# Compact per-head recurrent state in the RWKV scan, replacing the zero-padded block-diagonal pair layout

A Trainium2 kernel in Tile, reviewed for correctness before it was run.

## The reference

~~~python
import jax
import jax.numpy as jnp
from jax import lax
import numpy as np
D_MODEL = 2048
BATCH = 1
SEQ = 256
DEPTH = 2
GRID_W = 64
CTX_LEN = 256
MIX_WIDTH = D_MODEL
RET_WIDTH = D_MODEL // 4
RET_HEAD_DIM = 128
RET_HEADS = RET_WIDTH // RET_HEAD_DIM
RET_CHUNK = 128
RET_GN_EPS = 1e-5
MLA_WIDTH = D_MODEL // 2
MLA_V = 128
MLA_HEADS = MLA_WIDTH // MLA_V
MLA_NOPE = 128
MLA_ROPE = 64
Q_LORA = D_MODEL // 4
KV_LORA = D_MODEL // 8
ATTN_BLOCK = 128
ROPE_BASE = 10000.0
MLA_SCALE = (MLA_NOPE + MLA_ROPE) ** -0.5
RWKV_WIDTH = D_MODEL // 4
RWKV_HEAD = 64
RWKV_HEADS = RWKV_WIDTH // RWKV_HEAD
RWKV_LORA = 64
RWKV_FEAT = 3 * RWKV_WIDTH + 4 * RWKV_LORA
RWKV_GN_EPS = 64e-5
IN_WIDTHS = (RET_WIDTH, RET_WIDTH, RET_WIDTH, RET_WIDTH,
             Q_LORA, KV_LORA, MLA_ROPE, MLA_WIDTH,
             RWKV_FEAT, RWKV_WIDTH)
N_IN = sum(IN_WIDTHS)
ALPHA = (2 * DEPTH) ** 0.25
OUT_INIT = (8 * DEPTH) ** -0.25
LN_EPS = 1e-5
RMS_EPS = 1e-6
F32 = jnp.float32
kernel_name = 'hybrid_ret_mla_rwkv7_diffusion_block'
def split_cols(p, widths):
    out, start = [], 0
    for w in widths:
        out.append(p[..., start:start + w])
        start += w
    return out
def layer_norm(x, g, b, eps=LN_EPS):
    xf = x.astype(F32)
    mu = jnp.mean(xf, -1, keepdims=True)
    var = jnp.mean(jnp.square(xf - mu), -1, keepdims=True)
    return ((xf - mu) * lax.rsqrt(var + eps)).astype(x.dtype) * g + b
def rms_norm(x, g, eps=RMS_EPS):
    xf = x.astype(F32)
    return (xf * lax.rsqrt(jnp.mean(jnp.square(xf), -1, keepdims=True) + eps)).astype(x.dtype) * g
def head_group_norm(y, g, n_heads, eps):
    shp = y.shape
    yh = y.reshape(shp[:-1] + (n_heads, shp[-1] // n_heads)).astype(F32)
    mu = jnp.mean(yh, -1, keepdims=True)
    var = jnp.mean(jnp.square(yh - mu), -1, keepdims=True)
    return ((yh - mu) * lax.rsqrt(var + eps)).reshape(shp).astype(y.dtype) * g
def axial_rope(x, row, col):
    nf = MLA_ROPE // 4
    inv = ROPE_BASE ** (-jnp.arange(nf, dtype=F32) / nf)
    extra = (1,) * (x.ndim - 3)
    def rot(xh, pos):
        ang = pos.astype(F32)[:, None] * inv[None, :]
        ang = ang.reshape((ang.shape[0],) + extra + (nf,))
        cos, sin = jnp.cos(ang).astype(x.dtype), jnp.sin(ang).astype(x.dtype)
        x1, x2 = xh[..., :nf], xh[..., nf:]
        return jnp.concatenate([x1 * cos - x2 * sin, x2 * cos + x1 * sin], -1)
    half = MLA_ROPE // 2
    return jnp.concatenate([rot(x[..., :half], row), rot(x[..., half:], col)], -1)
def bidir_concat(a_ctx, a_lat):
    fwd = jnp.concatenate([a_ctx, a_lat], axis=1)
    bwd = jnp.concatenate([jnp.flip(a_ctx, 1), jnp.flip(a_lat, 1)], axis=1)
    return jnp.stack([fwd, bwd], 0)
def bidir_merge(y, n_ctx):
    y_ctx = y[0, :, :n_ctx] + jnp.flip(y[1, :, :n_ctx], 1)
    y_lat = y[0, :, n_ctx:] + jnp.flip(y[1, :, n_ctx:], 1)
    return y_ctx, y_lat
def centred_shift(p, mu):
    prev = jnp.pad(p[:, :-1], ((0, 0), (1, 0), (0, 0)))
    nxt = jnp.pad(p[:, 1:], ((0, 0), (0, 1), (0, 0)))
    return p + mu[0] * (prev - p) + mu[1] * (nxt - p)
def retention_bidir(q, k, v, decay_logit):
    out_dtype = q.dtype
    q, k, v = (t.astype(F32) for t in (q, k, v))
    n_dir, bsz, length, n_h, dh = q.shape
    C = RET_CHUNK
    nc = length // C
    k = k * dh ** -0.5
    q, k, v = (t.reshape(n_dir, bsz, nc, C, n_h, dh) for t in (q, k, v))
    log_g = jax.nn.log_sigmoid(decay_logit.astype(F32))
    i = jnp.arange(C, dtype=F32)
    rel = i[:, None] - i[None, :]
    dmask = jnp.where(rel >= 0, jnp.exp(jnp.maximum(rel, 0.0)[None, None] * log_g[:, :, None, None]), 0.0)
    s = jnp.einsum('dbnihe,dbnjhe->dbnhij', q, k) * dmask[:, None, None]
    intra = jnp.einsum('dbnhij,dbnjhe->dbnihe', s, v)
    zeta = jnp.exp((C - 1 - i)[None, :] * log_g[:, :, None])
    xi = jnp.exp((i + 1)[None, :] * log_g[:, :, None])
    u = jnp.einsum('dbnjhk,dhj,dbnjhv->ndbhkv', k, zeta, v)
    g_chunk = jnp.exp(C * log_g)[:, None, :, None, None]
    def step(state, u_n):
        return state * g_chunk + u_n, state
    _, s_prev = lax.scan(step, jnp.zeros(u.shape[1:], F32), u)
    cross = jnp.einsum('dbnihk,dhi,ndbhkv->dbnihv', q, xi, s_prev)
    return (intra + cross).reshape(n_dir, bsz, length, n_h * dh).astype(out_dtype)
def mla_attend(q_nope, q_rope, k_nope, k_rope, v):
    s = jnp.einsum('bqhd,bkhd->bhqk', q_nope, k_nope) + jnp.einsum('bqhr,bkr->bhqk', q_rope, k_rope)
    p = jax.nn.softmax(s.astype(F32) * MLA_SCALE, axis=-1).astype(v.dtype)
    return jnp.einsum('bhqk,bkhd->bqhd', p, v)
def rwkv7_bidir(r, k, v, w_lora, a_lora, w0, w2, a0, a2, k_k, k_a):
    out_dtype = r.dtype
    r, k, v, w_lora, a_lora = (t.astype(F32) for t in (r, k, v, w_lora, a_lora))
    n_dir, bsz, length, width = r.shape
    w_in_d = jnp.stack([w_lora[0, ..., :RWKV_LORA], w_lora[1, ..., RWKV_LORA:]])
    a_in_d = jnp.stack([a_lora[0, ..., :RWKV_LORA], a_lora[1, ..., RWKV_LORA:]])
    w_log = -jax.nn.softplus(-(w0[:, None, None] + jnp.einsum('dblr,drc->dblc', jnp.tanh(w_in_d), w2))) - 0.5
    decay = jnp.exp(-jnp.exp(w_log))
    a_rate = jax.nn.sigmoid(a0[:, None, None] + jnp.einsum('dblr,drc->dblc', a_in_d, a2))
    heads = lambda t: t.reshape(n_dir, bsz, length, RWKV_HEADS, RWKV_HEAD)
    kk = heads(k * k_k)
    kk = kk / jnp.maximum(jnp.sqrt(jnp.sum(jnp.square(kk), -1, keepdims=True)), 1e-12)
    k_eff = k * (1.0 + (a_rate - 1.0) * k_a)
    xs = tuple(jnp.moveaxis(t, 2, 0) for t in
               (heads(r), heads(decay), heads(k_eff), heads(v), -kk, kk * heads(a_rate)))
    def step(state, inp):
        r_t, w_t, k_t, v_t, a_t, b_t = inp
        sa = jnp.einsum('dbhvk,dbhk->dbhv', state, a_t)
        state = state * w_t[..., None, :] + sa[..., :, None] * b_t[..., None, :] + v_t[..., :, None] * k_t[..., None, :]
        return state, jnp.einsum('dbhvk,dbhk->dbhv', state, r_t)
    state0 = jnp.zeros((n_dir, bsz, RWKV_HEADS, RWKV_HEAD, RWKV_HEAD), F32)
    _, y = lax.scan(step, state0, xs)
    return jnp.moveaxis(y, 0, 2).reshape(n_dir, bsz, length, width).astype(out_dtype)
def mix_layer(x_lat, x_ctx, c, c_ctx, row, col, need_ctx, w_ada, b_ada, w_in, ret_decay_logit, ret_gn_g,
              mla_q_norm_g, mla_w_uq, mla_kv_norm_g, mla_w_ukv, rwkv_shift_mu, rwkv_w0, rwkv_w2, rwkv_a0,
              rwkv_a2, rwkv_k_k, rwkv_k_a, rwkv_r_k, rwkv_gn_g, w_out, ln_g, ln_b):
    bsz, n_lat = x_lat.shape[:2]
    n_ctx = x_ctx.shape[1]
    shift, scale, gate = jnp.split(jax.nn.silu(c) @ w_ada + b_ada, 3, axis=-1)
    shift_c, scale_c, gate_c = jnp.split(jax.nn.silu(c_ctx) @ w_ada + b_ada, 3, axis=-1)
    h_lat = x_lat * (1.0 + scale[:, None]) + shift[:, None]
    h_ctx = x_ctx * (1.0 + scale_c) + shift_c
    p_lat = split_cols(h_lat @ w_in, IN_WIDTHS)
    p_ctx = split_cols(h_ctx @ w_in, IN_WIDTHS)
    ret_seq = [bidir_concat(p_ctx[j], p_lat[j]).reshape(2, bsz, n_ctx + n_lat, RET_HEADS, RET_HEAD_DIM)
               for j in range(3)]
    ret_c, ret_l = bidir_merge(retention_bidir(ret_seq[0], ret_seq[1], ret_seq[2], ret_decay_logit), n_ctx)
    def ret_out(y, g):
        return head_group_norm(y, ret_gn_g, RET_HEADS, RET_GN_EPS) * jax.nn.silu(g)
    def q_heads(cq):
        q = (rms_norm(cq, mla_q_norm_g) @ mla_w_uq).reshape(cq.shape[:2] + (MLA_HEADS, MLA_NOPE + MLA_ROPE))
        return q[..., :MLA_NOPE], q[..., MLA_NOPE:]
    def kv_heads(ckv):
        kv = (rms_norm(ckv, mla_kv_norm_g) @ mla_w_ukv).reshape(ckv.shape[:2] + (MLA_HEADS, MLA_NOPE + MLA_V))
        return kv[..., :MLA_NOPE], kv[..., MLA_NOPE:]
    kn_c, v_c = kv_heads(p_ctx[5])
    kr_c = p_ctx[6]
    kn_l, v_l = kv_heads(p_lat[5])
    kr_l = axial_rope(p_lat[6], row, col)
    kn_all = jnp.concatenate([kn_c, kn_l], 1)
    kr_all = jnp.concatenate([kr_c, kr_l], 1)
    v_all = jnp.concatenate([v_c, v_l], 1)
    qn_l, qr_l = q_heads(p_lat[4])
    qr_l = axial_rope(qr_l, row, col)
    n_blk = n_lat // ATTN_BLOCK
    def to_blocks(t):
        return jnp.moveaxis(t.reshape((bsz, n_blk, ATTN_BLOCK) + t.shape[2:]), 1, 0)
    mla_l = lax.map(lambda qb: mla_attend(qb[0], qb[1], kn_all, kr_all, v_all), (to_blocks(qn_l), to_blocks(qr_l)))
    mla_l = jnp.moveaxis(mla_l, 0, 1).reshape(bsz, n_lat, MLA_WIDTH)
    feat_c = centred_shift(p_ctx[8], rwkv_shift_mu)
    feat_l = centred_shift(p_lat[8], rwkv_shift_mu)
    rw_seq = split_cols(bidir_concat(feat_c, feat_l), (RWKV_WIDTH,) * 3 + (2 * RWKV_LORA,) * 2)
    rw_c, rw_l = bidir_merge(rwkv7_bidir(rw_seq[0], rw_seq[1], rw_seq[2], rw_seq[3], rw_seq[4], rwkv_w0, rwkv_w2,
                                         rwkv_a0, rwkv_a2, rwkv_k_k, rwkv_k_a), n_ctx)
    def rwkv_out(y, feat, g):
        r_, k_, v_ = split_cols(feat, (RWKV_WIDTH,) * 3)
        shp = r_.shape[:-1] + (RWKV_HEADS, RWKV_HEAD)
        bonus = jnp.sum((r_ * k_).reshape(shp) * rwkv_r_k, -1, keepdims=True) * v_.reshape(shp)
        return (head_group_norm(y, rwkv_gn_g, RWKV_HEADS, RWKV_GN_EPS) + bonus.reshape(r_.shape)) * jax.nn.silu(g)
    def merge(ret_y, mla_y, rw_y, p, feat):
        return jnp.concatenate([ret_out(ret_y, p[3]), mla_y * jax.nn.silu(p[7]), rwkv_out(rw_y, feat, p[9])], -1) @ w_out
    x_lat_new = layer_norm(ALPHA * x_lat + gate[:, None] * merge(ret_l, mla_l, rw_l, p_lat, feat_l), ln_g, ln_b)
    if not need_ctx:
        return x_lat_new, x_ctx
    qn_c, qr_c = q_heads(p_ctx[4])
    mla_c = mla_attend(qn_c, qr_c, kn_c, kr_c, v_c).reshape(bsz, n_ctx, MLA_WIDTH)
    x_ctx_new = layer_norm(ALPHA * x_ctx + gate_c * merge(ret_c, mla_c, rw_c, p_ctx, feat_c), ln_g, ln_b)
    return x_lat_new, x_ctx_new
def setup_inputs(seed: int = 0) -> dict:
    key = jax.random.key(seed)
    ks = jax.random.split(key, 25)
    nrm = lambda k, shape: jax.random.normal(k, shape, F32)
    L = DEPTH
    gam = 1.0 - 2.0 ** (-5.0 - np.arange(RET_HEADS))
    ret_logit0 = jnp.asarray(np.log(gam / (1.0 - gam)), F32)
    return {
        'x': nrm(ks[0], (BATCH, SEQ, D_MODEL)),
        'c': nrm(ks[1], (BATCH, D_MODEL)),
        'ctx': nrm(ks[2], (BATCH, CTX_LEN, D_MODEL)),
        'c_ctx': nrm(ks[3], (D_MODEL,)),
        'w_ada': nrm(ks[4], (L, D_MODEL, 3 * D_MODEL)) * D_MODEL ** -0.5,
        'b_ada': 0.02 * nrm(ks[5], (L, 3 * D_MODEL)),
        'w_in': nrm(ks[6], (L, D_MODEL, N_IN)) * D_MODEL ** -0.5,
        'ret_decay_logit': ret_logit0 + 0.1 * nrm(ks[7], (L, 2, RET_HEADS)),
        'ret_gn_g': 1.0 + 0.02 * nrm(ks[8], (L, RET_WIDTH)),
        'mla_q_norm_g': 1.0 + 0.02 * nrm(ks[9], (L, Q_LORA)),
        'mla_w_uq': nrm(ks[10], (L, Q_LORA, MLA_HEADS * (MLA_NOPE + MLA_ROPE))) * Q_LORA ** -0.5,
        'mla_kv_norm_g': 1.0 + 0.02 * nrm(ks[11], (L, KV_LORA)),
        'mla_w_ukv': nrm(ks[12], (L, KV_LORA, MLA_HEADS * (MLA_NOPE + MLA_V))) * KV_LORA ** -0.5,
        'rwkv_shift_mu': jax.random.uniform(ks[13], (L, 2, RWKV_FEAT), F32, 0.0, 0.5),
        'rwkv_w0': jnp.linspace(-6.0, -1.0, RWKV_WIDTH, dtype=F32) + 0.1 * nrm(ks[14], (L, 2, RWKV_WIDTH)),
        'rwkv_w2': 0.5 * nrm(ks[15], (L, 2, RWKV_LORA, RWKV_WIDTH)) * RWKV_LORA ** -0.5,
        'rwkv_a0': 0.1 * nrm(ks[16], (L, 2, RWKV_WIDTH)),
        'rwkv_a2': 0.5 * nrm(ks[17], (L, 2, RWKV_LORA, RWKV_WIDTH)) * RWKV_LORA ** -0.5,
        'rwkv_k_k': 0.85 + 0.05 * nrm(ks[18], (L, RWKV_WIDTH)),
        'rwkv_k_a': 1.0 + 0.05 * nrm(ks[19], (L, RWKV_WIDTH)),
        'rwkv_r_k': 0.1 * nrm(ks[20], (L, RWKV_HEADS, RWKV_HEAD)),
        'rwkv_gn_g': 1.0 + 0.02 * nrm(ks[21], (L, RWKV_WIDTH)),
        'w_out': nrm(ks[22], (L, MIX_WIDTH, D_MODEL)) * MIX_WIDTH ** -0.5 * OUT_INIT,
        'ln_g': 1.0 + 0.02 * nrm(ks[23], (L, D_MODEL)),
        'ln_b': 0.02 * nrm(ks[24], (L, D_MODEL)),
    }
def reference(x, c, ctx, c_ctx, w_ada, b_ada, w_in, ret_decay_logit, ret_gn_g, mla_q_norm_g, mla_w_uq,
              mla_kv_norm_g, mla_w_ukv, rwkv_shift_mu, rwkv_w0, rwkv_w2, rwkv_a0, rwkv_a2, rwkv_k_k, rwkv_k_a,
              rwkv_r_k, rwkv_gn_g, w_out, ln_g, ln_b):
    n_lat = x.shape[1]
    rows = n_lat // GRID_W
    row = jnp.repeat(jnp.arange(rows, dtype=jnp.int32), GRID_W, total_repeat_length=rows * GRID_W)
    col = jnp.arange(rows * GRID_W, dtype=jnp.int32) % GRID_W
    x_lat, x_ctx = x, ctx
    for l in range(DEPTH):
        x_lat, x_ctx = mix_layer(
            x_lat, x_ctx, c, c_ctx, row, col, l < DEPTH - 1,
            w_ada[l], b_ada[l], w_in[l], ret_decay_logit[l], ret_gn_g[l], mla_q_norm_g[l], mla_w_uq[l],
            mla_kv_norm_g[l], mla_w_ukv[l], rwkv_shift_mu[l], rwkv_w0[l], rwkv_w2[l], rwkv_a0[l], rwkv_a2[l],
            rwkv_k_k[l], rwkv_k_a[l], rwkv_r_k[l], rwkv_gn_g[l], w_out[l], ln_g[l], ln_b[l])
    return x_lat
_drawn_inputs = setup_inputs
def setup_inputs(seed=0):
    import zlib
    import numpy as np
    out = dict(_drawn_inputs(seed))
    spreads = {}
    factors = {'b_ada': 3.993,
     'ret_gn_g': 8.0,
     'mla_q_norm_g': 8.0,
     'mla_kv_norm_g': 8.0,
     'rwkv_w2': 4.486,
     'rwkv_a0': 8.0,
     'rwkv_gn_g': 8.0}
    for name, (base, spread) in spreads.items():
        noise = np.random.default_rng([zlib.crc32(name.encode()), seed]).standard_normal(out[name].shape)
        drawn = base * np.exp(spread * noise) if base else spread * noise
        out[name] = jnp.asarray(drawn.astype(out[name].dtype))
    for name, factor in factors.items():
        out[name] = (out[name] * factor).astype(out[name].dtype)
    return out
~~~

## The kernel before

This version passed the check below.

Parts that the change does not touch are left out, as marked.

~~~python
import math
from contextlib import ExitStack
import numpy as np
import concourse.bass as bass
import concourse.tile as tile
from concourse import mybir
from concourse._compat import with_exitstack
F32 = mybir.dt.float32
BF16 = mybir.dt.bfloat16
F32R = mybir.dt.float32r
AF = mybir.ActivationFunctionType
ALU = mybir.AluOpType
AX = mybir.AxisListType
PSUM = bass.MemoryType.PSUM
DRAM = bass.MemoryType.DRAM
L = 2
D = 2048
KT = D // 128
T = 512
NCTX = 256
N_IN = 6208
ALPHA = (2 * L) ** 0.25
LN_EPS = 1e-5
RMS_EPS = 1e-6
RET_EPS = 1e-5
RW_EPS = 64e-5
MLA_SCALE = 192 ** -0.5
RET_SCALE = 128 ** -0.5
CDEC = math.exp(-0.5)
FILL = [
# ... lines 31 to 38 left out
NRAW = 9
HPO = 300
RP = True
NHI = 4
SUBE = ((1,), (1,))
GRAN = 3
MOVE = 0
YE = 10
DUTY = 0.9
RES = 5
YA = 4
CUT = 1
APRE = 1
BEFORE = (12, 0)
ADQ = 0.3
NLATE = 3
NADA = 1
XR = 2
START = ((0, 2), (2, 4), (4, 8), (8, 12), (12, 16))
NLN = 0
NORM = (0, 1, 2)
NK = 2
NSTG = 3
LAG = 1
C_RQ, C_RK, C_RV, C_RG = 0, 512, 1024, 1536
C_CQ, C_CKV, C_KR, C_MG = 2048, 2560, 2816, 2880
C_FEAT, C_WG = 3904, 5696
CST = {}
# ... lines 67 to 71 left out
NCST = _off
def shape_constants():
# ... lines 74 to 96 left out
    put("val", np.tile(np.array([[-CDEC / 2, CDEC / 2, RMS_EPS, -0.5, 0, 0, 0, 0]]), (128, 1)))
# ... lines 98 to 102 left out
PR = {}
# ... lines 104 to 108 left out
NPR = _off
KORDER = list(range(12, 16)) + list(range(4, 12)) + list(range(0, 4))
PRSRC = ("rwkv_w0", "rwkv_a0", "rwkv_k_k", "rwkv_k_a", "rwkv_r_k", "rwkv_gn_g", "mla_q_norm_g", "mla_kv_norm_g",
# ... lines 112 to 122 left out
def hybrid_kernel(ctx, tc, I, out, dbg=None, layers=L):
# ... lines 124 to 126 left out
    TT = nc.vector.tensor_tensor
    TS = nc.vector.tensor_scalar
    STT = nc.vector.scalar_tensor_tensor
# ... lines 130 to 134 left out
    cp = ctx.enter_context(tc.tile_pool(name="const", bufs=1))
    hp = ctx.enter_context(tc.tile_pool(name="hy", bufs=1))
    wp = ctx.enter_context(tc.tile_pool(name="w", bufs=3))
    stp = ctx.enter_context(tc.tile_pool(name="stg", bufs=NSTG))
    dr = ctx.enter_context(tc.tile_pool(name="scr", bufs=1, space=DRAM))
    pm = ctx.enter_context(tc.tile_pool(name="pmain", bufs=3, space=PSUM))
    psm = ctx.enter_context(tc.tile_pool(name="psm", bufs=4, space=PSUM))
    pa = ctx.enter_context(tc.tile_pool(name="pa", bufs=1, space=PSUM))
    def pbank(shape, name="sm"):
        return psm.tile(shape, F32, tag="sm", name=name)
    cst = cp.tile([128, CST["mkf"][0]], F32, name="cst")
    masks = cp.tile([128, 2, 128], BF16, name="masks")
# ... lines 147 to 153 left out
    scv = cp.tile([128, KT + 15, 2], F32, name="scv")
    adaT = [cp.tile([128, 48, 2], F32, name=f"adaT{l}") for l in range(L)]
    prm = cp.tile([128, 2 * KT + L * NPR], F32, name="prm")
# ... lines 157 to 159 left out
    dpr = [cp.tile([128, 48], F32, name=f"dpr{l}") for l in range(L)]
    with tc.tile_pool(name="ini", bufs=1) as ip:
        m32 = ip.tile([128, 256], F32, name="m32")
# ... lines 163 to 165 left out
        cth = ip.tile([128, 2, KT], F32, name="cth")
# ... lines 167 to 184 left out
    def ret_decay(mp, l):
        lg = cp.tile([128, 8], F32, name=f"lg{l}")
        nc.sync.dma_start(out=lg, in_=I["ret_decay_logit"][l].rearrange("d h -> (d h)").unsqueeze(0)
                            .to_broadcast([128, 8]))
        e, q, z2, s = (mp.tile([128, 8], F32, tag=f"lg{i}", name=f"lg{i}", bufs=1) for i in range(4))
# ... lines 190 to 210 left out
    def split(raw, pool, bufs, sub):
        hi = pool.tile([128, raw.shape[1], raw.shape[2]], F32R, tag="whi", name="whi", bufs=bufs)
        lo = pool.tile([128, raw.shape[1], raw.shape[2]], F32R, tag="wlo", name="wlo", bufs=bufs)
# ... lines 214 to 216 left out
    def stream(src, kn, cn, pool):
        h = 512 // cn
        res = []
        for i in range(0, kn, h):
            raw = pool.tile([128, h, cn], F32, tag="raw", name="raw", bufs=2)
# ... lines 222 to 242 left out
    def units():
        i = 0
        while True:
            def load(j, tag, bufs):
                src = pieces[j][0]
                loaded[j] = wp.tile([128, src.shape[1], src.shape[2]], F32, tag=tag, name=tag, bufs=bufs)
# ... lines 249 to 307 left out
    def mm3(ps, ah, al, bh, bl, first, last):
        mm(ps, lhsT=ah, rhs=bh, start=first, stop=False)
        mm(ps, lhsT=ah, rhs=bl, start=False, stop=False)
        mm(ps, lhsT=al, rhs=bh, start=False, stop=last)
    def split_act(dst_h, dst_l, src):
        act(out=dst_h, in_=src, func=AF.Copy)
# ... lines 314 to 316 left out
    def ada_part(ps):
        part = stp.tile([128, 512], F32, tag="stg", name="apart")
        copy_a(part[:, :ps.shape[1]], ps)
        return part
    def ada_end(l, f0, ps, part, n=4, which=None):
        for q in which or range(n):
            nc.tensor.transpose(ps[:, 128 * q:128 * q + 128], part[:, 128 * q:128 * q + 128], idn)
        if which and which[-1] < n - 1:
            return
        o = PR["bada"][0] + f0
        s4 = stp.tile([128, 4, 2], F32, tag="s4", name="s4", bufs=1)
        nc.vector.tensor_reduce(out=s4[:, :n], in_=ps[:, :128 * n].rearrange("p (q g u) -> p q u g", g=4, u=32)[:, :, 0:2],
                                axis=AX.X, op=ALU.add)
        TT(out=adaT[l][:, f0:f0 + n, :], in0=s4[:, :n],
           in1=prT[l][:, o:o + n].unsqueeze(2).to_broadcast([128, n, 2]), op=ALU.add)
    def ada_first(l, f0, n, xp):
        cn = 128 * n
        ps = pa.tile([128, 512], F32, tag="pa", name="adap", bufs=1)
        wv = I["w_ada"][l].rearrange("(k p) c -> p k c", p=128)
        h = 2048 // cn
        for kc in range(0, KT, h):
            raw = xp.tile([128, h, cn], F32, tag="xraw", name="xraw", bufs=4)
# ... lines 339 to 350 left out
    def ada_pieces(l, b):
        wv = I["w_ada"][l].rearrange("(k p) c -> p k c", p=128)
        st = {}
        def use(raw, k):
            if k == 0:
                flush("ada")
                st["ps"] = pa.tile([128, 512], F32, tag="pa", name="adap", bufs=1)
# ... lines 358 to 366 left out
    def sub_engine(l):
        return lambda k: (nc.vector, nc.gpsimd)[SUBE[l][k % len(SUBE[l])]]
    scr = {}
    for n, k in (("g", 16), ("cq", 4), ("ckv", 2), ("kr", 1), ("rq", 4), ("rk", 4), ("rv", 4), ("yr", 4), ("ya", 8), ("yw", 4)):
        for l in range(layers):
            scr[n, l] = dr.tile([k, 128, T], F32, name=f"s_{n}{l}")
    x1s = dr.tile([2, 128, D], F32, name="x1s")
    gates = [dr.tile([KT, 2, 128], F32, name=f"gates{l}") for l in range(layers)]
    state = {}
    def group(l, pairs, steps, sub, held=0, part=False):
        wv = I["w_in"][l].rearrange("(k p) c -> p k c", p=128)
        ps, acc = {}, {}
        def use(st, p, k0, cn):
            o = 0
            for i, (w, lat, ev) in enumerate(pairs[p][1]):
# ... lines 382 to 384 left out
                if k0 == k1:
                    shape = [128, T - a]
                    ps[p, i] = pbank(shape, "pmx") if p < held else pm.tile(shape, F32, tag="pm", name="pm")
                for q, (hi, lo) in enumerate(st):
                    k = k0 + q
                    H = state["H", l][k]
                    for n, (x, y) in enumerate(((hi, 0), (hi, 1), (lo, 0))):
                        mm(ps[p, i][:w], lhsT=x[:, o:o + w], rhs=H[y][:, a:], start=(k == k1 and n == 0),
                           stop=(k == k2 - 1 and n == 2))
                        if n < GRAN:
                            yield 0.11 if lat else 0.22
                    if not GRAN:
                        yield 0.33 if lat else 0.66
                if k == k2 - 1:
# ... lines 399 to 401 left out
                    elif k1 == 0:
                        acc[p, i] = state["part"].tile([128, T - a], F32, tag=f"ac{p}{i}", name="pacc", bufs=1)
# ... lines 404 to 419 left out
    def feat_specs(l, hf):
        last = l == L - 1
        specs = []
        for n in range(3):
            def ev(j, n=n):
                return lambda: ev_feat(l, 4 * n + 2 * hf + j, state["ft", l, hf][n][:, j])
            specs.append((C_FEAT + 512 * n + 256 * hf, [(128, last and n == 0, ev(j)) for j in range(2)]))
        return specs
    def spaced(x):
        return 4 * int(x) + int(4 * min(1.0, (x - int(x)) / DUTY))
    def plan():
        for l in range(layers):
            last = l == L - 1
            lora = [(C_FEAT + 1536, [(128, False, lambda l=l, j=j: ev_feat(l, 12 + j, state["lora", l][j], j == 0))
                                     for j in range(2)])]
            fA, fB = feat_specs(l, 0), feat_specs(l, 1)
            seq = []
            def proj(name, *pairs):
                for p in pairs:
                    seq.extend((name, pc) for pc in group(l, [p], [(0, KT)], sub_engine(l)))
            def tiles(name, n, w=128, lat=False, sc_=1.0):
                return [[(w, lat, lambda i=i + q, l=l: ev_scr(name, l, i, scale=sc_, w=w)) for q in range(min(2, n))]
                        for i in range(0, n, 2)]
# ... lines 443 to 453 left out
            proj("cq", *[(C_CQ + 256 * i, t) for i, t in enumerate(tiles("cq", 4, lat=last))])
            for nm, c, la, sc_ in (("rv", C_RV, False, 1.0), ("rk", C_RK, False, RET_SCALE), ("rq", C_RQ, last, 1.0)):
                proj("ret", *[(c + 256 * i, t) for i, t in enumerate(tiles(nm, 4, lat=la, sc_=sc_))])
            for n, i in enumerate(KORDER[::2]):
# ... lines 458 to 504 left out
    def new_H(k, name):
        return (hp.tile([128, T], F32R, tag=f"Hh{k}", name=name), hp.tile([128, T], F32R, tag=f"Hl{k}", name=name))
    def make_H(l, z, k, sca, sft):
        if isinstance(z, list):
            ps = pm.tile([128, T], F32, tag="pm", name="hT")
# ... lines 510 to 513 left out
        H = new_H(k, "H")
        state.setdefault(("H", l), {})[k] = H
        hf = stp.tile([128, T], F32, tag="stg", name="hf")
# ... lines 517 to 520 left out
    def ev_scr(name, l, i, lat=False, scale=1.0, w=128):
        def f(ps):
            n = ps.shape[1]
            s = stp.tile([128, T], F32, tag="stg", name="stg")
# ... lines 525 to 527 left out
    def ev_gate(l, i):
        def f(ps):
            n = ps.shape[1]
            t = stp.tile([128, T], F32, tag="stg", name="gth")
            s = stp.tile([128, T], F32, tag="stg", name="stg")
# ... lines 533 to 535 left out
        return f
    def ev_feat(l, i, dst, tanh=False):
        def f(ps):
            n = ps.shape[1]
# ... lines 540 to 550 left out
    def rwkv(rp, l, last):
        twl, al = state["lora", l]
        hs = lambda h: slice(64 * h, 64 * h + 64)
        v4 = lambda ap: ap.rearrange("p (c t) -> p c t", t=64)
        chain = lambda: tc.high_priority(offset=HPO)
        half, Z = {}, [None, None]
        def open_half(hf):
            run_to(f"lora{l}" if hf == 0 else f"fB{l}")
            kF = state["ft", l, hf][1]
            h = half[hf] = dict(kk=rp.tile([128, 2, T], F32, tag="kkF", name="kkF", bufs=1),
                                w2=rp.tile([128, 2, 256], F32, tag="w2t", name="w2t", bufs=1), sq=[])
# ... lines 562 to 564 left out
            for j in range(2):
                sq = rp.tile([128, T], F32, tag="tb", name="sq", bufs=6)
                act(out=sq, in_=kF[:, j], func=AF.Square, scale=prc(l, "kk", 2 * hf + j))
                h["sq"].append(sq)
        def key_norms(hf):
# ... lines 570 to 575 left out
            h["rn"] = rp.tile([128, 2, 4, 2], F32, tag="rn", name="rn", bufs=1)
            TS(out=h["rn"], in0=ss, scalar1=2.0, scalar2=1e-24, op0=ALU.mult, op1=ALU.max)
            nc.gpsimd.tensor_tensor(out=h["rn"], in0=h["rn"], in1=val(3).to_broadcast([128, 16]), op=ALU.pow)
        def unit_keys(hf, j):
            kF, h = state["ft", l, hf][1], half[hf]
            nr = pbank([128, T], "nr")
            for t in range(4):
                for p in range(2):
                    mm(nr[64 * p:64 * p + 64, 128 * t:128 * t + 128],
                       lhsT=h["rn"][:, j, t, p:p + 1].to_broadcast([128, 64]), rhs=idn, start=True, stop=True)
            STT(out=h["kk"][:, j], in0=kF[:, j], scalar=prc(l, "kk", 2 * hf + j), in1=nr, op0=ALU.mult,
                op1=ALU.mult)
        class Segment:
            def __init__(self, n):
                self.n, (self.hf, self.seg) = n, divmod(n, 2)
                self.need = not (last and self.seg == 0)
                self.NY = 128 if self.need else 64
                self.s0 = self.seg * NCTX
                self.sg = slice(self.s0, self.s0 + NCTX)
                self.c0 = 2 * self.hf
                self.F = state["ft", l, self.hf]
                self.AR, self.pC, self.bf = {}, {}, {}
        def prepare(S, d, j):
            rF, kF, vF = S.F
            h = half[S.hf]
            if d not in S.AR:
                S.AR[d] = rp.tile([128, 2, 4, 128], F32, tag="AR", name="AR", bufs=3)
                S.pC[d] = rp.tile([128, 2, 4], F32, tag="pC", name="pC", bufs=4)
            ar, pc, sg, c = S.AR[d], S.pC[d], S.sg, S.c0 + j
            fwd = (lambda ap: ap[:, ::-1]) if d else (lambda ap: ap)
            hp0 = 64 * d
# ... lines 607 to 610 left out
            th = rp.tile([128, 2, NCTX], F32, tag="tb", name="th", bufs=6)
            act(out=fwd(th[:, 0]), in_=z[:, 0], func=AF.Tanh, scale=0.5, bias=dpc(l, 14 + 4 * d + c))
            act(out=fwd(th[:, 1]), in_=z[:, 1], func=AF.Tanh, scale=0.5, bias=dpc(l, 22 + 4 * d + c))
            w = rp.tile([128, 2, 4, 65], F32, tag="w", name="w", bufs=2)
            nc.gpsimd.memset(w[:, :, :, 0], 0.0)
            thv = th[:, 0].rearrange("p (c t) -> p c t", t=64)
            act(out=w[:, 0, :, 1:65], in_=thv, func=AF.Exp, scale=-CDEC / 2, bias=val(0))
# ... lines 618 to 622 left out
            Px, Pi, Ri = w[:, 0, :, 0:64], w[:, 0, :, 1:65], w[:, 1, :, 1:65]
            nc.gpsimd.tensor_copy(out=pc[:, j], in_=w[:, 0, :, 64])
            kkv = v4(fwd(h["kk"][:, j, sg]))
            STT(out=ar[:, j, :, 0:64], in0=Px, scalar=-1.0, in1=kkv, op0=ALU.mult, op1=ALU.mult)
            PT = nc.gpsimd.tensor_tensor if RP else TT
# ... lines 628 to 633 left out
            bf = S.bf[d, j] = rp.tile([128, 4, 2, 64], F32, tag="tb", name="bf", bufs=6)
# ... lines 635 to 643 left out
        ORDER = [(d, j) for d in range(2) for j in range(2)]
        def grams(S, d, j):
            ar, bf, mk, NY = S.AR[d], S.bf[d, j], masks[:, d], S.NY
            gps = [pbank([128, 4, 128], "gram") for p in range(2)]
            for i in range(4):
# ... lines 649 to 652 left out
            for p in range(2):
                with chain():
                    TT(out=S.G[:, d, :, 2 * j + p, :NY], in0=gps[p][:, :, :NY],
                       in1=mk[:, :NY].unsqueeze(1).to_broadcast([128, 4, NY]), op=ALU.mult)
            bs = rp.tile([128, 4, 128], F32, tag="bs", name="bs", bufs=1)
            nc.gpsimd.tensor_tensor(out=bs, in0=bf.rearrange("p c a t -> p c (a t)"),
                                    in1=S.pC[d][:, j].unsqueeze(2).to_broadcast([128, 4, 128]), op=ALU.mult)
            return bs
        def token_major(S, d, j, bs):
            tp = pbank([128, 4, 128], "bkT")
            for i in range(4):
                nc.tensor.transpose(tp[:, i], bs[:, i], idn)
            act(out=S.BK[d][:, :, j, :], in_=tp, func=AF.Copy)
        def inverse_blocks(S):
            Gr = S.G.rearrange("p d i h c -> p (d i h) c")
            Mt = {}
            for n in (1, 0):
                m = rp.tile([128, 16, 32], F32, tag="tb", name="Mt", bufs=6)
                for b in range(2):
                    bs = slice(32 * b, 32 * b + 32)
                    with chain():
                        nc.vector.transpose(out=m[bs], in_=Gr[bs, :, 32 * b + 16 * n:32 * b + 16 * n + 16]
                                            .rearrange("p r t -> p t r"))
                        copy_a(m[64 + 32 * b:96 + 32 * b], m[bs])
                Mt[n] = m
            W32 = rp.tile([128, 16, 32], F32, tag="bs", name="S", bufs=1)
            with chain():
                nc.gpsimd.memset(W32, 0.0)
                for q in range(2):
                    nc.gpsimd.memset(W32[64 * q:64 * q + 64].rearrange("p a b -> p (a b)")[:, q:512:34], 1.0)
            with chain():
                for s in range(31, 0, -1):
                    r0 = s // 2
                    n = 16 - r0
                    tmp = rp.tile([128, 256], F32, tag="W", name="stmp", bufs=4)
# ... lines 688 to 690 left out
                    for tv, (a, b) in zip(tvs, parts):
                        TT(out=tv, in0=W32[:, r0:, s:s + 1].to_broadcast([128, n, b - a]),
                           in1=Mt[s // 16][:, s % 16:s % 16 + 1, a:b].to_broadcast([128, n, b - a]), op=ALU.mult)
                    for tv, (a, b) in zip(tvs, parts):
                        TT(out=W32[:, r0:, a:b], in0=W32[:, r0:, a:b], in1=tv, op=ALU.add)
                for b in range(2):
                    bs = slice(32 * b, 32 * b + 32)
                    for q in range(2):
                        nc.vector.transpose(out=Gr[bs, :, bs].rearrange("p r t -> p t r")[:, q::2],
                                            in_=W32[64 * q + 32 * b:64 * q + 32 * b + 32])
        def inverse_rest(S):
            Gr = S.G.rearrange("p d i h c -> p (d i h) c")
            lo, hi = slice(0, 32), slice(32, 64)
            TA = [rp.tile([128, 16, 32], F32, tag="tb", name="TA", bufs=6) for d in range(2)]
# ... lines 705 to 722 left out
                      lambda c: Gr[lo, 8 * c:8 * c + 8, hi])
        def scan(S, hook):
            rF, kF, vF = S.F
            s0, need, AR, BK, pC = S.s0, S.need, S.AR, S.BK, S.pC
            G = [S.G[:, d] for d in range(2)]
            Y = S.Y = rp.tile([128, 4, 256], F32, tag="Y", name="Y", bufs=1)
            Zc = rp.tile([128, 2, 2, 128], F32, tag="bs", name="Zc", bufs=1)
            xyt = pbank([128, 2, 256], "xy")
            xy = [xyt[:, d] for d in range(2)]
            uz = [pbank([128, 512], "uz") for d in range(2)]
            W = [None, None]
            def values(d, i):
                flat = vF.rearrange("p j t -> p (j t)")
# ... lines 736 to 741 left out
                W[d] = rp.tile([128, 256], F32, tag="W", name="W", bufs=4)
# ... lines 743 to 745 left out
            def from_values(d, i):
                for h in range(4):
                    for r in halves:
                        mm(xy[d][r, hs(h)], lhsT=G[d][64:128, i, h, r], rhs=W[d][64:128, hs(h)],
                           start=(h == 0 and d == 0), stop=(Z[d] is None and h == 3 and d == 1 and r.start == 0))
            def decayed(d, i):
                with chain():
                    nc.gpsimd.tensor_tensor(out=Zc[:, d], in0=Z[d],
                                            in1=pC[d][:, :, i:i + 1].to_broadcast([128, 2, 128]), op=ALU.mult)
            for d in range(2):
                if Z[d] is not None:
                    decayed(d, 0)
                values(d, 0)
            hook("S")
            M("zp")
            for d in range(2):
                from_values(d, 0)
            for i in range(4):
                for d in range(2):
                    if Z[d] is not None:
                        for j in range(2):
                            for r in halves:
                                mm(xy[d][r, 128 * j:128 * j + 128], lhsT=AR[d][:, j, i, r], rhs=Z[d][:, j, :],
                                   start=False, stop=(d == 1 and j == 1 and r.start == 0))
                with chain():
                    copy_a(Y[0:64, i % 2::2, :], xyt[0:64])
                hook(f"A{i}")
                M("xy")
                for d in range(2):
                    for h in range(4):
                        mm(uz[d][0:64, hs(h)], lhsT=G[d][0:64, i, h, 0:64], rhs=Y[0:64, 2 * d + i % 2, hs(h)],
                           start=True, stop=True)
                    with chain():
                        copy_a(W[d][0:64], uz[d][0:64, 0:256])
                M("u")
                if not (S.seg == 1 and i == 3):
                    for d in range(2):
                        zp = uz[d][:, 256:384].rearrange("p (j e) -> p j e", j=2)
                        for h in range(4):
                            j, p = divmod(h, 2)
                            mm(zp[hs(p), j], lhsT=BK[d][:, i, j, hs(p)], rhs=W[d][:, hs(h)], start=True, stop=True)
                        Zn = Zb[d][i % 2]
                        with chain():
                            for p in range(2):
                                if Z[d] is None:
                                    nc.vector.tensor_copy(out=Zn[hs(p), :, hs(p)], in_=zp[hs(p)])
                                else:
                                    TT(out=Zn[hs(p), :, hs(p)], in0=Zc[hs(p), d, :, hs(p)], in1=zp[hs(p)], op=ALU.add)
                        Z[d] = Zn
                        if i < 3:
                            decayed(d, i + 1)
                if need:
                    for d in range(2):
                        for h in range(4):
                            mm(xy[d][64:128, hs(h)], lhsT=G[d][0:64, i, h, 64:128], rhs=W[d][0:64, hs(h)], start=False,
                               stop=(d == 1 and h == 3))
                    for d in range(2):
                        c = 3 - i if d else i
                        if i < 2:
                            copy_a(Y[64:128, c], xy[d][64:128])
                        else:
                            TT(out=Y[64:128, c], in0=Y[64:128, c], in1=xy[d][64:128], op=ALU.add)
                if i < 3:
                    hook(f"B{i}")
                    M("zq")
                    for d in range(2):
                        values(d, i + 1)
                    M("zp")
                    for d in range(2):
                        from_values(d, i + 1)
        def norm(S):
# ... lines 817 to 819 left out
            sm = rp.tile([128, 4, 16], F32, tag="gst", name="gst", bufs=1)
            mean, var, rs = sm[64:128, 0], sm[64:128, 1], sm[64:128, 2]
            PT = nc.gpsimd.tensor_tensor if RP else TT
            nc.vector.tensor_reduce(out=mean, in_=yq, axis=AX.X, op=ALU.add)
            TS(out=mean, in0=mean, scalar1=1.0 / 64, scalar2=None, op0=ALU.mult)
            PT(out=yq, in0=yq, in1=mean.unsqueeze(2).to_broadcast([64, 16, 64]), op=ALU.subtract)
            for n in range(0, 16, 8):
                y2 = rp.tile([128, 8, 64], F32, tag="tb", name="y2", bufs=6)
                act(out=y2[64:128], in_=yq[:, n:n + 8], func=AF.Square)
                nc.vector.tensor_reduce(out=var[:, n:n + 8], in_=y2[64:128], axis=AX.X, op=ALU.add)
            TS(out=var, in0=var, scalar1=1.0 / 64, scalar2=RW_EPS, op0=ALU.mult, op1=ALU.add)
            nc.gpsimd.tensor_tensor(out=rs, in0=var, in1=val(3)[64:128].to_broadcast([64, 16]), op=ALU.pow)
            PT(out=yq, in0=yq, in1=rs.unsqueeze(2).to_broadcast([64, 16, 64]), op=ALU.mult)
            S.rkk = stp.tile([128, 2, NCTX], F32, tag="rkk", name="rkk", bufs=1)
            for j in range(2):
                STT(out=S.rkk[:, j], in0=rF[:, j, sg], scalar=prc(l, "rk", S.c0 + j), in1=kF[:, j, sg],
                    op0=ALU.mult, op1=ALU.mult)
        def finish(S):
# ... lines 838 to 850 left out
            nc.sync.dma_start(out=scr["yw", l][c0:c0 + 2, :, sg].rearrange("k p t -> p k t"), in_=rkk)
        Zb = None
        M("begin")
        open_half(0)
# ... lines 855 to 860 left out
        for d, j in ORDER:
            prepare(S, d, j)
            M("z0")
        for n in range(4):
            if S.seg == 0:
                Z[:] = [None, None]
                Zb = [[rp.tile([128, 2, 128], F32, tag=f"Zb{d}{q}", name=f"Zb{d}{q}") for q in range(2)]
                      for d in range(2)]
                for d in range(2):
                    for q in range(2):
                        nc.gpsimd.memset(Zb[d][q], 0.0)
            S.G = rp.tile([128, 2, 4, 4, 128], F32, tag="G", name="G", bufs=1)
            S.BK = [rp.tile([128, 4, 2, 128], F32, tag="BK", name="BK", bufs=2) for d in range(2)]
            copies = []
            for d, j in ORDER:
                bs = grams(S, d, j)
                copies.append(lambda d=d, j=j, bs=bs: token_major(S, d, j, bs))
                M("gram")
                if len(copies) > 1:
# ... lines 880 to 904 left out
            S = N
# ... lines 906 to 908 left out
    def reload(mp, name, l, i0, n, tag, lat=False, w=128, bufs=1):
        a = NCTX if lat else 0
        t = mp.tile([128, n, T], F32, tag=tag, name=tag, bufs=bufs)
# ... lines 912 to 925 left out
    def mla(mp, l, last):
        a = NCTX if last else 0
        rot = mp.tile([128, 640], F32, tag="rot", name="rot", bufs=1)
        nc.sync.dma_start(out=rot, in_=I["rot"])
        def tmp(name):
            return mp.tile([128, T], F32, tag="Pm", name=name, bufs=4)
# ... lines 932 to 934 left out
        def pair(n, tag):
            return [mp.tile([128, n, T], F32R, tag=tag + p, name=tag + p, bufs=1) for p in ("h", "l")]
        def rope(x):
# ... lines 938 to 940 left out
            t = mp.tile([128, NCTX], F32, tag="half", name="ropet", bufs=2)
# ... lines 942 to 946 left out
        krh, krl = (mp.tile([128, T], F32R, tag="kr" + p, name="kr" + p, bufs=1) for p in ("h", "l"))
        split_act(krh, krl, kr)
        ones = mp.tile([128, NCTX], F32, tag="half", name="ones", bufs=2)[:, 0:128]
# ... lines 950 to 980 left out
        def project(h0):
# ... lines 982 to 990 left out
            qrs = [mp.tile([128, T], F32R, tag=f"qrs{h}", name=f"qrs{h}", bufs=1) for h in range(2)]
# ... lines 992 to 1000 left out
            def rotary():
                rope(qr)
                for h in range(2):
                    hs, os = slice(64 * h, 64 * h + 64), slice(64 - 64 * h, 128 - 64 * h)
                    act(out=qrs[h][hs, a:], in_=qr[hs, a:], func=AF.Copy)
                    TT(out=qrs[h][os, a:], in0=qr[hs, a:], in1=qrs[h][hs, a:].bitcast(F32), op=ALU.subtract)
            defer("rope", rotary)
            yield
# ... lines 1009 to 1017 left out
            v = [mp.tile([128, 4, 2, 128], F32R, tag="v" + p, name="v" + p, bufs=1) for p in ("h", "l")]
# ... lines 1019 to 1022 left out
            for t in range(0, 4, 2):
                ps = pbank([128, 2, 256], "pj")
                for q in range(2):
                    ts = slice(128 * (t + q), 128 * (t + q) + 128)
                    for k in range(2):
                        mm(ps[:, q], lhsT=kh[:, k, ts], rhs=st[k][0], start=(k == 0), stop=False)
                        mm(ps[:, q], lhsT=kl[:, k, ts], rhs=st[k][0], start=False, stop=False)
                        mm(ps[:, q], lhsT=kh[:, k, ts], rhs=st[k][1], start=False, stop=(k == 1))
                split_act(v[0][:, t:t + 2].rearrange("p q h e -> p q (h e)"),
                          v[1][:, t:t + 2].rearrange("p q h e -> p q (h e)"), ps)
                yield
        def scores(h, lat, qt):
# ... lines 1035 to 1039 left out
            s = pbank([128, nk], "s")
            mm(s, lhsT=qn[0][:, p, qs], rhs=kn[0][:, p, :nk], start=True, stop=False)
            mm(s, lhsT=qn[0][:, p, qs], rhs=kn[1][:, p, :nk], start=False, stop=False)
            mm(s, lhsT=qn[1][:, p, qs], rhs=kn[0][:, p, :nk], start=False, stop=False)
            mm(s, lhsT=qrs[p][:, qs], rhs=krh[:, :nk], start=False, stop=False)
            mm(s, lhsT=qrs[p][:, qs], rhs=krl[:, :nk], start=False, stop=True)
            stt = mp.tile([128, 4], F32, tag="sst", name="sst", bufs=3)
            nc.vector.reduce_max(out=stt[:, 0:1], in_=s, axis=AX.X)
# ... lines 1048 to 1055 left out
        for h0 in range(0, 8, 2):
# ... lines 1057 to 1064 left out
            for n, (h, lat) in enumerate(blocks):
# ... lines 1066 to 1073 left out
                PT = [mp.tile([128, 4, NCTX], F32R, tag="PT" + p, name="PT" + p, bufs=1) for p in ("h", "l")]
# ... lines 1075 to 1091 left out
                yo = mp.tile([128, NCTX], F32, tag="half", name="yo", bufs=2)
# ... lines 1093 to 1097 left out
    def retention(mp, l, last):
        a = NCTX if last else 0
        lg = decays[l]
        dst = mp.tile([128, 4, 640], F32, tag="dst", name="dst", bufs=1)
# ... lines 1102 to 1104 left out
        def head(h):
            E = mp.tile([128, 2, 640], F32, tag="E", name="E", bufs=1 if last else 2)
# ... lines 1107 to 1109 left out
            Dm = mp.tile([128, 2, T], F32, tag="Dm", name="Dm", bufs=2)
# ... lines 1111 to 1121 left out
            v = mp.tile([128, 4, 128], F32, tag="rvt", name="rvt", bufs=2)
            copy_a(v, vp)
            SD = mp.tile([128, 2, T], F32, tag="SD", name="SD", bufs=2)
            SL = mp.tile([128, 2, NCTX], F32, tag="SL", name="SL", bufs=2)
# ... lines 1126 to 1135 left out
            st = mp.tile([128, 4, 8], F32, tag="rst", name="rst", bufs=2)
            yn = mp.tile([128, 4, 128], F32, tag="ryn", name="ryn", bufs=2)
# ... lines 1138 to 1147 left out
            TS(out=st[:, tsl, 1], in0=st[:, tsl, 7], scalar1=RET_EPS, scalar2=None, op0=ALU.add)
            nc.gpsimd.tensor_tensor(out=st[:, tsl, 0], in0=st[:, tsl, 1], in1=val(3).to_broadcast([128, nq]),
                                    op=ALU.pow)
            for t in qts:
# ... lines 1152 to 1157 left out
            yo = mp.tile([128, T], F32, tag="yo", name="yo", bufs=2)
# ... lines 1159 to 1175 left out
    def out_proj(zp, l, last):
        Y, z, own = {}, {}, {}
        tts = (2, 3) if last else (0, 1, 2, 3)
        def second(pool):
            own["p"] = pool
            z.update({t: pool.tile([128, D], F32, tag=f"z{t}", name=f"z{t}", bufs=1) for t in tts})
            own["bst"] = pool.tile([128, 4, 4, 6], F32, tag="lst", name="lst", bufs=1)
            own["mv"] = pool.tile([128, 4, 4], F32, tag="lmv", name="lmv", bufs=1)
            return own["mv"]
        gb, acc, xr, late = {}, {}, {}, []
        def gate_row():
            ps = pbank([32, 128], "gT")
            nc.tensor.transpose(ps, adaT[l][:, 32:48, :].rearrange("p f g -> p (f g)"), idn)
            row = own["p"].tile([32, 128], F32, tag="grow", name="grow", bufs=1)
            copy_a(row, ps)
            nc.sync.dma_start(out=gates[l].rearrange("f g p -> (f g) p"), in_=row)
        def use(st, cb, i):
# ... lines 1193 to 1195 left out
            if i == 0:
                if cb == 0:
                    flush("ada")
                for n, t in enumerate(tts):
                    if last:
                        acc[cb, t] = [pm, pm, pm, pa, psm, psm, psm, psm][2 * cb + n].tile(
                            [128, 512], F32, tag=["pm", "pm", "pm", "pa", "sm", "sm", "sm", "sm"][2 * cb + n], name="acc")
                    elif cb % 2 or (cb == 2 and n == 3):
                        acc[cb, t] = pbank([128, 512], "acc")
                    elif n == 3:
                        acc[cb, t] = pa.tile([128, 512], F32, tag="pa", name="acc")
                    else:
                        acc[cb, t] = pm.tile([128, 512], F32, tag="pm", name="acc")
            if i == 12:
                for g in ((0,) if last else (0, 1)):
                    gb[cb, g] = own["p"].tile([128, 4, 128], F32, tag=f"gb{g}", name="gb", bufs=2)
                    nc.sync.dma_start(out=gb[cb, g], in_=gates[l][4 * cb:4 * cb + 4, g, :].unsqueeze(0)
                                        .to_broadcast([128, 4, 128]))
                for t in tts:
                    xr[cb, t] = own["p"].tile([128, 512], F32, tag="xr", name="xr", bufs=XR)
# ... lines 1216 to 1220 left out
                    nc.sync.dma_start(out=xr[cb, t], in_=src)
            if cb == 3 and i >= KT - NLATE:
                late.append((i, st[0]))
                if i < KT - 1:
# ... lines 1225 to 1228 left out
            for t in tts:
                ts = slice(128 * t, 128 * t + 128)
                for n, (hi, lo) in todo:
                    for m, (x, y) in enumerate(((0, hi), (1, hi), (0, lo))):
                        mm(acc[cb, t], lhsT=Y[n][x][:, ts], rhs=y, start=(n == 0 and m == 0),
                           stop=(n == KT - 1 and m == 2))
                        if m < GRAN:
                            yield 0.22
# ... lines 1237 to 1248 left out
        def statistics(t):
# ... lines 1250 to 1252 left out
            TS(out=mv[:, t, 3:4], in0=mv[:, t, 0:1], scalar1=-1.0, scalar2=None, op0=ALU.mult)
            nc.gpsimd.tensor_tensor(out=mv[:, t, 2:3], in0=mv[:, t, 1:2], in1=val(3), op=ALU.pow)
            nc.gpsimd.tensor_tensor(out=mv[:, t, 3:4], in0=mv[:, t, 3:4], in1=mv[:, t, 2:3], op=ALU.mult)
        def gated(n):
            for product in [gated_y(zp, l, Y, i, last) for i in range(len(Y), n)]:
                product()
        first = [gated_y(zp, l, Y, i, last) for i in range(YA)]
        def gated_first():
            for product in first:
# ... lines 1262 to 1271 left out
    def ln_affine(zp, l, z, store):
        for c in range(4):
            csl = slice(512 * c, 512 * c + 512)
            gb = zp.tile([128, 2, 512], F32, tag="lgb", name="lgb", bufs=2)
            nc.sync.dma_start(out=gb[:, 0], in_=I["ln_g"][l:l + 1, csl].to_broadcast([128, 512]))
            nc.sync.dma_start(out=gb[:, 1], in_=I["ln_b"][l:l + 1, csl].to_broadcast([128, 512]))
            for t in (2, 3):
                zz = z[t][:, csl]
                TT(out=zz, in0=zz, in1=gb[:, 0], op=ALU.mult)
                nc.gpsimd.tensor_tensor(out=zz, in0=zz, in1=gb[:, 1], op=ALU.add)
                store(t - 2, csl, zz)
    def ln_final(gb, z, mv):
# ... lines 1284 to 1287 left out
        for t, c in ((2, 0), (2, 1), (3, 0)):
            zz, csl = piece_of(t, c)
            act(out=zz, in_=zz, func=AF.Identity, scale=mv[:, t, 2:3], bias=mv[:, t, 3:4])
            nc.gpsimd.tensor_tensor(out=zz, in0=zz, in1=gb[:, 0, csl], op=ALU.mult)
            nc.gpsimd.tensor_tensor(out=zz, in0=zz, in1=gb[:, 1, csl], op=ALU.add)
            store(t, c)
# ... lines 1294 to 1301 left out
    def feats(l, fp, hf):
        r = fp.tile([128, 2, T], F32, tag="rF", name="rF")
        k = fp.tile([128, 2, T], F32, tag="kF", name="kF")
        v = fp.tile([128, 2, T], F32, tag="vF", name="vF")
        state["ft", l, hf] = (r, k, v)
    def open_layer(l):
        fpc = tc.tile_pool(name=f"ft{l}", bufs=2)
        fp = fpc.__enter__()
        twl = fp.tile([128, T], F32, tag="twl", name="twl", bufs=1)
        al = fp.tile([128, T], F32, tag="al", name="al", bufs=1)
# ... lines 1312 to 1314 left out
    def layer(l, fpc, fp):
        now[0] = l
        last = l == L - 1
        with tc.tile_pool(name=f"rw{l}", bufs=1) as rp:
# ... lines 1319 to 1326 left out
        with tc.tile_pool(name=f"ml{l}", bufs=1) as mp:
            mla(mp, l, last)
        run_to(f"ret{l}")
        if last:
            with tc.tile_pool(name=f"z{l}", bufs=1) as zp:
# ... lines 1332 to 1336 left out
                with tc.tile_pool(name=f"re{l}", bufs=1) as mp:
# ... lines 1338 to 1342 left out
                with tc.tile_pool(name="fin", bufs=1) as fin:
                    gb = fin.tile([128, 2, D], F32, name="lgf")
# ... lines 1345 to 1351 left out
        ypc = tc.tile_pool(name=f"y{l}", bufs=1, side="right")
# ... lines 1353 to 1357 left out
        with tc.tile_pool(name=f"re{l}", bufs=1) as mp:
# ... lines 1359 to 1361 left out
        with tc.tile_pool(name=f"z{l}", bufs=1) as zp:
# ... lines 1363 to 1370 left out
            s2 = zp.tile([128, KT, 2], F32, tag="s2", name="s2", bufs=1)
            b2 = zp.tile([128, KT, 2], F32, tag="b2", name="b2", bufs=1)
# ... lines 1373 to 1398 left out
    with tc.tile_pool(name="xin", bufs=1) as xp:
        state["part"] = xp
        for k0, k1 in START:
            limit[0] = marks["first0"] * k0 // KT
            xt = xp.tile([128, 4, T], F32, tag="xt", name="xt", bufs=1)
# ... lines 1404 to 1415 left out
_INS = ['x', 'ctx', 'w_ada', 'w_in', 'ret_decay_logit', 'mla_w_uq', 'mla_w_ukv', 'rwkv_w2', 'rwkv_a2', 'w_out',
        'ln_g', 'ln_b']
def kernel(**inputs):
# ... lines 1419 to 1424 left out
    for name, a in [(n, inputs[n]) for n in _INS] + [("cst", cst), ("dst", dst), ("rot", rot), ("prm", prm),
# ... lines 1426 to 1428 left out
        aps[name] = nc.dram_tensor(f"in_{name}", a.shape, mybir.dt.from_np(a.dtype), kind="ExternalInput").ap()
    out = nc.dram_tensor("out", (1, 256, D), F32, kind="ExternalOutput").ap()
# ... lines 1431 to 1435 left out
~~~

## The change

The scan kept the state of each head pair as a block-diagonal 128 by 128 tile, so that one matmul over 128 rows served both heads. This version stores only the two 64 by 64 blocks, stacked on the partitions as `[128, 2, 64]`. It contracts each head over its own 64 partitions. The zero fills of `Zb` disappear, the decay product on GpSimd covers half the elements, and the state update becomes one vector instruction per direction instead of two.

~~~diff
--- before.py
+++ after.py
@@ -725,9 +725,9 @@
             rF, kF, vF = S.F
             s0, need, AR, BK, pC = S.s0, S.need, S.AR, S.BK, S.pC
             G = [S.G[:, d] for d in range(2)]
             Y = S.Y = rp.tile([128, 4, 256], F32, tag="Y", name="Y", bufs=1)
-            Zc = rp.tile([128, 2, 2, 128], F32, tag="bs", name="Zc", bufs=1)
+            Zc = rp.tile([128, 2, 2, 64], F32, tag="bs", name="Zc", bufs=1)
             xyt = pbank([128, 2, 256], "xy")
             xy = [xyt[:, d] for d in range(2)]
             uz = [pbank([128, 512], "uz") for d in range(2)]
             W = [None, None]
@@ -750,9 +750,9 @@
                            start=(h == 0 and d == 0), stop=(Z[d] is None and h == 3 and d == 1 and r.start == 0))
             def decayed(d, i):
                 with chain():
                     nc.gpsimd.tensor_tensor(out=Zc[:, d], in0=Z[d],
-                                            in1=pC[d][:, :, i:i + 1].to_broadcast([128, 2, 128]), op=ALU.mult)
+                                            in1=pC[d][:, :, i:i + 1].to_broadcast([128, 2, 64]), op=ALU.mult)
             for d in range(2):
                 if Z[d] is not None:
                     decayed(d, 0)
                 values(d, 0)
@@ -762,12 +762,13 @@
                 from_values(d, 0)
             for i in range(4):
                 for d in range(2):
                     if Z[d] is not None:
-                        for j in range(2):
+                        for h in range(4):
+                            j, p = divmod(h, 2)
                             for r in halves:
-                                mm(xy[d][r, 128 * j:128 * j + 128], lhsT=AR[d][:, j, i, r], rhs=Z[d][:, j, :],
-                                   start=False, stop=(d == 1 and j == 1 and r.start == 0))
+                                mm(xy[d][r, hs(h)], lhsT=AR[d][hs(p), j, i, r], rhs=Z[d][hs(p), j],
+                                   start=False, stop=(d == 1 and h == 3 and r.start == 0))
                 with chain():
                     copy_a(Y[0:64, i % 2::2, :], xyt[0:64])
                 hook(f"A{i}")
                 M("xy")
@@ -785,13 +786,12 @@
                             j, p = divmod(h, 2)
                             mm(zp[hs(p), j], lhsT=BK[d][:, i, j, hs(p)], rhs=W[d][:, hs(h)], start=True, stop=True)
                         Zn = Zb[d][i % 2]
                         with chain():
-                            for p in range(2):
-                                if Z[d] is None:
-                                    nc.vector.tensor_copy(out=Zn[hs(p), :, hs(p)], in_=zp[hs(p)])
-                                else:
-                                    TT(out=Zn[hs(p), :, hs(p)], in0=Zc[hs(p), d, :, hs(p)], in1=zp[hs(p)], op=ALU.add)
+                            if Z[d] is None:
+                                nc.vector.tensor_copy(out=Zn, in_=zp)
+                            else:
+                                TT(out=Zn, in0=Zc[:, d], in1=zp, op=ALU.add)
                         Z[d] = Zn
                         if i < 3:
                             decayed(d, i + 1)
                 if need:
@@ -863,13 +863,10 @@
             M("z0")
         for n in range(4):
             if S.seg == 0:
                 Z[:] = [None, None]
-                Zb = [[rp.tile([128, 2, 128], F32, tag=f"Zb{d}{q}", name=f"Zb{d}{q}") for q in range(2)]
+                Zb = [[rp.tile([128, 2, 64], F32, tag=f"Zb{d}{q}", name=f"Zb{d}{q}") for q in range(2)]
                       for d in range(2)]
-                for d in range(2):
-                    for q in range(2):
-                        nc.gpsimd.memset(Zb[d][q], 0.0)
             S.G = rp.tile([128, 2, 4, 4, 128], F32, tag="G", name="G", bufs=1)
             S.BK = [rp.tile([128, 4, 2, 128], F32, tag="BK", name="BK", bufs=2) for d in range(2)]
             copies = []
             for d, j in ORDER:
~~~

## The check

The check is the build for the chip, then a run in the instruction-level simulator with its race detector on. The run must end, and the outputs must be finite and agree with the reference within bounds. The ways it can end:

A. it passes
B. a data race: two accesses to the same memory (SBUF, PSUM or DRAM) that nothing orders, a PSUM bank conflict among them
C. a semaphore race: a wait that different increments can meet, or an increment or clear that is not ordered with a wait and can change what the wait sees
D. deadlock or hang: instructions wait on each other for ever, whether the build finds the cycle, the simulator stops, or the run times out
E. NaN or inf turns up in an output or on the way
F. wrong values: finite, but they differ from the reference by more than the check allows
G. a read of memory that was never written or still holds another tile's data, or an access out of bounds
H. the build refuses the kernel: no space, an operand or instruction that the hardware rules do not allow, or a check of the builder such as low-precision accumulation
I. the chip stops the program with an error

## The review, before the run

**Algebra and layout.** The old product read `AR[d][:, j, i, r]` against `Z[d][:, j, :]`. Only `Z[hs(p), :, hs(p)]` was nonzero, so output column 128j+64p+e summed over partitions `hs(p)` alone. The new call writes `xy[d][r, hs(h)]` with `j, p = divmod(h, 2)`. Its columns 64h..64h+63 equal 128j+64p.., and it contracts `AR[d][hs(p), ...]` with `Z[d][hs(p), j]`. The result is the same. Both operands start at partition 64p. Each is 64 by 64, and so is the output. `from_values` already runs matmuls on rows 64:128 into both output halves, so the operand form is not new.

**State update.** `zp` is `uz[d][:, 256:384]` viewed as `[128, 2, 64]`. The four matmuls on `zp[hs(p), j]` fill all of it. `TT(out=Zn, in0=Zc[:, d], in1=zp, ...)` has matching shapes, one PSUM operand, and SBUF operands that start at partition 0. `pC[d][:, :, i:i + 1]` is `[128, 2, 1]`, so its broadcast to `[128, 2, 64]` is legal.

**Uninitialised reads.** The removed memset supplied the off-diagonal zeros, and those cells no longer exist. At `seg == 0`, `i == 0`, `tensor_copy(out=Zn, in_=zp)` writes all of `Zb[d][0]`. At `i == 1` the add writes all of `Zb[d][1]`. `Zc[:, d]` is written in full by `decayed(d, i + 1)` before the add that reads it. The second segment begins with `decayed(d, 0)` into its new `Zc`. No visible reader needs the old width.

**Reuse and slots.** Step i reads `Zb[d][(i-1)%2]` and writes `Zb[d][i%2]`, across the segment boundary too (3 gives 1, then 0). The next half's `Zb` tiles share single slots. Their first write moves from an early GpSimd memset to the scan's vector write. Every accessor of the old tiles precedes that write in the code, so no slot cycle appears. `Zc` shrinks inside tag `bs`, whose slot is sized by the larger `bs` and `W32` tiles. Tile still emits all the semaphores.

**Accumulation flags.** `xyt` is 512 fp32 columns, one bank. `from_values` starts at `d == 0, h == 0` for each half and sets the bits on every column of both directions. The following `start=False` products therefore add. The stop moves from `j == 1` to `h == 3`, still the last product on partitions 0:64. With `need`, the upper half is closed by the later `G[d][0:64, ...]` products. Without `need`, the `r.start == 0` stop suggests that `halves` holds only the lower half, and this is unchanged.

**Least trusted place.** The loop `for h in range(4)` now alternates row tiles 0:64 and 64:128 into the same bank and the same output quadrants. For `r = 0:64`, h=0 uses rows 0:63 and h=1 uses rows 64:127, with at most one matmul of the other half between them. Each is 64 columns wide. The Trainium skill's PSUM page says that concurrent TensorE writes from different row tiles of one tiling mode into one bank and quadrant raise a collision on the chip. Four columns are already enough for that error.

The old K=128 product avoided the pattern. `grams` gives each p its own bank, although capacity alone explains that. No line here puts a wait between the two tiles beyond what Tile adds for the same bank.

Three points count against a failure in this check. The writes hit disjoint columns. They come from one engine, whose matmuls start and complete in program order according to the Trainium skill's TensorE page. The run is in a simulator, where a detector of unordered accesses would normally take one PE queue as ordered. This point is not fully closed by the code, and on silicon it deserves its own test.

**Numerics.** The removed terms were exact zeros. The dtype stays fp32 and the recurrence is the same.

Chances: A 77%, B 10%, C 1%, D 3%, E 1%, F 3%, G 2%, H 2%, I 1%.

Forecast: A

## The result

The version failed with a data race.

~~~text
PsumBankConflict: PSUM bank conflict (core 0): PE WRITE(xy_2847) and the earlier PE WRITE(xy_2847) both use PSUM bank 6, partitions 0-31, and nothing orders them: the earlier instruction is PE instruction #1414 and engine PE is only synchronized with PE instructions through #1397. PSUM collision: two Tensor Engine matmuls from different row tiles (stationary operands at SBUF partitions 64 and 0, tiling mode 64x64) write the same PSUM bank quadrant (partitions 0-63 and 0-63) without ordering. The PE array runs different row tiles of one tiling mode concurrently; on trn2 this is NRT error 1004 (PSUM_COLLISION) at 4 or more fp32 columns per matmul and silently wrong sums at 1-2 columns. Order the two with a semaphore wait, or put them on different banks. (neuron-cc's scheduler fences such pairs, in a pass concourse does not run; Tile serializes the accesses to each PSUM bank.)
Prior Instruction I-2970 :  PE Matmult out=[dt.float32@xy_2847_set+448:[[512, 64], [1, 64]]] in=[dt.float32@W_2946_set+16576:[[256, 64], [1, 64]], dt.float32@G_2225_set+265088:[[4096, 64], [1, 64]]] start_tensor_calc=False stop_tensor_calc=False tile_size=(64, 64) tile_position=(64, 0) 
Current Instruction I-2972 :  PE Matmult out=[dt.float32@xy_2847_set:[[512, 64], [1, 64]]] in=[dt.float32@Zb00_2221_set:[[128, 64], [1, 64]], dt.float32@AR_2001_set+128:[[1024, 64], [1, 64]]] start_tensor_calc=False stop_tensor_calc=False tile_size=(64, 64) tile_position=(0, 0) 
~~~

## Why

The fault is the new state product in `scan`: `mm(xy[d][r, hs(h)], lhsT=AR[d][hs(p), j, i, r], rhs=Z[d][hs(p), j], ...)`. It contracts over 64 partitions, starting at 0 for even h and at 64 for odd h. Nearby matmuls on the PE queue write the same PSUM tile from the other row half, and in the reported pair nothing orders the two.

The offsets in the message identify both instructions:

- **Earlier write.** `xy` has 512 fp32 columns, so +448 is partition 0, d=1 (256) plus 192, which is h=3. `W` has 256 per row, and 16576 = 64·256 + 192, so it starts at partition 64 in the columns of h=3. `G` has 4096 per row, and 265088 = 64·4096 + 2944. The remainder is 2048 + 512 + 384, which gives d=1, i=1, h=3, r from 0. This is the matmul of `from_values(1, 1)` with `lhsT=G[d][64:128, i, h, r]`, at `tile_position=(64, 0)`.
- **Current write.** Offset 0 of `xy` is d=0, h=0. `AR` has 1024 per row, so +128 is j=0, i=1, r from 0. `Zb00` at offset 0, with row step 128, is the compact `[128, 2, 64]` tile. This is the first state product of trip i=1, at `tile_position=(0, 0)`.

At the end of trip i=0, `from_values(d, i + 1)` runs for both directions. The state products of trip i=1 follow directly in code. The two matmuls read different SBUF rows, use the same 64x64 tiling mode and write partitions 0–63 of bank 6. The PE was known to be synchronized with its own work only through #1397, and the earlier write is #1414. PE program order did not count as ordering. The disjoint columns, 448–511 against 0–63, did not matter either.

Trip i=0 of a first segment cannot show this, because `Z[d] is None` skips the state product. `from_values` alone always uses rows 64:128.

The same pattern occurs again inside the new loop. h = 0, 1, 2, 3 alternates rows 0:64 and 64:128 into the same bank and quadrants, and the step from d=0, h=3 to d=1, h=0 does so once more. The simulator stopped before it could report those pairs (not run).

In the version before, the product `lhsT=AR[d][:, j, i, r], rhs=Z[d][:, j, :]` contracted over all 128 partitions. It therefore was not another row tile of the 64x64 mode, and that version passed.

No later repair is shown. The smallest one the evidence supports is to restore the K=128 product with what it needs. That means `Zb` as `[128, 2, 128]`, its zero fill, the diagonal-block update of `Zn`, and the matching width of `Zc` and `decayed`. This is the earlier code, whose pass is shown. It removes the concurrent row tiles, so it is a cure and does not merely silence the check.

The compact shapes of `Zb` and `Zc`, the single-instruction `Zn` update and the removed memset did not cause the message. They go back because the K=128 product needs block-diagonal zeros and the earlier code is the form whose pass is shown.

Reordering the h loop alone would not be enough, since `from_values` on rows 64:128 still precedes a product on rows 0:64. The tool itself suggests a semaphore wait between the two, or different banks (neither run). A wait would be needed at every unordered change of row half on one bank and quadrant. Different banks would split sums that `from_values` and the state product now accumulate in the same columns. The cost of either, and how to express it here, are not shown. The run also does not settle whether the compact arithmetic would have met the value bounds.

## On a chip

Yes, it would be expected to do harm: the Trainium skill's PSUM page measures error 1004 on trn2 when two row tiles of one tiling mode write one bank and quadrant at 4 or more fp32 columns, and these matmuls write 64. The tool message states the same, but no chip run of this kernel is shown, so whether this pair overlaps in time is not measured.

## The review in hindsight

The review named the mechanism under "Least trusted place" and gave B only 10%, so it had the cause but chose another letter.

The step that went wrong is: "in a simulator, where a detector of unordered accesses would normally take one PE queue as ordered". That was assumed without support. The rule it had just cited concerns two writes by the same engine, so order within that engine cannot be the defence. "The writes hit disjoint columns" was no defence either, because the rule goes by bank and quadrant. The review also wrote that no line puts a wait between the two tiles "beyond what Tile adds for the same bank". It left open whether Tile adds one between two matmuls of the same PE queue; the message, although it says that Tile serializes the accesses to each PSUM bank, shows that nothing ordered this pair.

For this hazard it looked only inside the new h loop. It took `from_values` as reassurance: "so the operand form is not new". That is right about the operand form, but those matmuls on `G[d][64:128, ...]` are the other party in the reported pair. Listing start row, K and output quadrant of consecutive PE writes to `xyt` would have shown 64 followed by 0 at trip i=1, before the h loop alternates at all. The same list for the old code shows 64 with K=64 followed by a product with K=128 at that point. The old code does change row half within K=64 on partitions 64:128, before and after the `G[d][0:64, ...]` products, but there data dependences through instructions of other engines that read `xy` or `uz` stand between. Both are consistent with its pass.

The layout, slot and accumulation-flag arguments are not contradicted by the run.

## What to carry to other kernels

When a change cuts a matmul's contraction from 128 partitions to 64 or fewer, list the PE writes to each PSUM bank in order, with their start row, tile size and output quadrant, and compare all those with no wait between them, not just adjacent ones: the reported pair is I-2970 and I-2972. Two row tiles of one tiling mode on one bank and quadrant need a semaphore wait or an explicit drain between them, or separate banks or quadrants; program order on the PE and disjoint columns are not enough. Include the unchanged matmuls on either side of the new ones. Zero padding to full K may be what keeps such writes out of separate row tiles, so weigh that before removing it.
